# A change to a kernel

A Trainium2 kernel in raw Bass. Each change is traced through the code before it is run; then its result is given, and at the end why.

## The inputs

From the reference program:

~~~python
D_MODEL = 1024
BATCH = 1
SEQ = 512
DEPTH = 2
N_MIXERS = 2
N_NSA_LAYERS = (DEPTH + 1) // 2
N_HGRN_LAYERS = DEPTH // 2
NSA_HEADS = 16
NSA_KV_GROUPS = 4
NSA_GROUP_SIZE = NSA_HEADS // NSA_KV_GROUPS
NSA_HEAD_DIM = D_MODEL // NSA_HEADS
NSA_Q_DIM = NSA_HEADS * NSA_HEAD_DIM
NSA_KV_DIM = NSA_KV_GROUPS * NSA_HEAD_DIM
NSA_IN_DIM = NSA_Q_DIM + 6 * NSA_KV_DIM + 3 * NSA_HEADS
CMP_BLOCK = 32
CMP_STRIDE = 16
SEL_BLOCK = 64
N_SELECT = 8
WINDOW = 512
Q_BLOCK = 32
FORCED_SCORE = 1.0e4
REL_BUCKETS = 32
REL_MAX_DISTANCE = 1024
HGRN_EXPAND = 128
HGRN_HEADS = D_MODEL // HGRN_EXPAND
HGRN_KEY_DIM = HGRN_EXPAND
HGRN_VALUE_DIM = D_MODEL // HGRN_HEADS
HGRN_F_DIM = HGRN_HEADS * HGRN_KEY_DIM
HGRN_IN_DIM = 2 * HGRN_F_DIM + 2 * D_MODEL
HGRN_CHUNK = 32
MOE_GROUPS = 4
MOE_EXPERTS_PER_GROUP = 4
MOE_EXPERTS = MOE_GROUPS * MOE_EXPERTS_PER_GROUP
MOE_TOP_K = 2
MOE_FF = 512
MOE_ROW_BLOCK = 128
NORM_EPS = 1e-6
HEAD_DIM = 64
D_FF = 2752
A_HEADS = 6
A_WIDTH = 384
def setup_inputs(seed=0):
    out = dict(first_inputs(seed))
    for name, value in second_inputs(seed + 1).items():
        if name != "x":
            out[name + "_2"] = value
    return out
def setup_inputs(seed=0):
    import zlib
    import numpy as np
    out = dict(_drawn_inputs(seed))
    spreads = {}
    factors = {'norm_g': 3.33,
     'nsa_q_gain': 8.0,
     'nsa_k_gain': 8.0,
     'nsa_cmp_pe': 6.578,
     'hgrn_lower_bounds': 7.655,
     'hgrn_out_gain': 6.9,
     'ffn1_norm_2': 3.292,
     'rwkv_a0_2': 2.866,
     'rwkv_k_k_2': 8.0,
     'rwkv_k_a_2': 4.81,
     'rwkv_ln_w_2': 5.805,
     'rwkv_ln_b_2': 8.0,
     'rwkv_vres_mu_2': 44.427,
     'rwkv_v0_2': 67.989,
     'dsa_kv_norm_2': 8.0,
     'ffn2_norm_2': 4.671,
     'final_norm_2': 22.117}
    for name, (base, spread) in spreads.items():
        noise = np.random.default_rng([zlib.crc32(name.encode()), seed]).standard_normal(out[name].shape)
        drawn = base * np.exp(spread * noise) if base else spread * noise
        out[name] = jnp.asarray(drawn.astype(out[name].dtype))
    for name, factor in factors.items():
        out[name] = (out[name] * factor).astype(out[name].dtype)
    return out
~~~

## The kernel

This version passes the check below. Parts that the changes do not touch are left out, as marked.

~~~python
from contextlib import ExitStack
from itertools import chain
import numpy as np
import concourse.bass as bass
from concourse import mybir
ALU = mybir.AluOpType
ACT = mybir.ActivationFunctionType
F32 = mybir.dt.float32
F32R = mybir.dt.float32r
I32 = mybir.dt.int32
AX = mybir.AxisListType.X
NEG = -1.0e30
# ... lines 13 to 15 left out
SLOT = 4096
ARENA = 26240
# ... lines 18 to 23 stand in the diff
         ("vmu", 1), ("w0", 6), ("a0", 6), ("lora", 768), ("kk", 6), ("ka", 6), ("rk", 6), ("lnw", 6),
# ... lines 25 to 49 left out
    def mark(self, *key):
        self.n += self.step
        if key:
            self.table[key] = self.n
        return self.sem, self.step
    def also(self, *key):
        self.table[key] = self.n
    def at(self, *key):
        return self.sem, self.table[key] if self.final else 0
# ... lines 59 to 61 left out
    def wait_ge(self, sem, value):
        if value > self.known.get(id(sem), 0):
            self.known[id(sem)] = value
            self.e.wait_ge(sem, value)
    def chain(self):
        self.wait_ge(self.sem, self.n)
class Count:
    def op(self, *args, **kw):
        return self
    then_inc = wait_ge = dma_start = indirect_dma_start = matmul = transpose = activation = op
# ... lines 72 to 81 left out
    def take(self, key, *ends):
        i = self.n % len(self.bufs)
        self.n += 1
        self.place[key], self.before_it[key], self.ends[i] = i, self.ends[i], ends
        return self.bufs[i]
    def buf(self, key):
        return self.bufs[self.place.get(key, 0)]
    def before(self, key):
        return [signal.at(*event) for signal, *event in self.before_it[key]]
# ... lines 91 to 93 left out
def by_halves(x):
    return x.rearrange("p (a b) -> p b a", a=2)
def by_pairs(x):
    return x.rearrange("p (b a) -> p a b", a=2)
def in_halves(x):
    return x.rearrange("p (a b) -> p a b", a=2)
# ... lines 100 to 110 left out
def build(nc, T, out):
    ctx = ExitStack()
    with ctx:
# ... lines 114 to 117 left out
        def both(name, n):
            with nc.sbuf_tensor(name, [128, n], F32) as a:
                pass
            return a, sb(name + "_r", [128, n], F32R)
        slot_bufs = [sb(f"slot{i}", [128, SLOT])[:, :] for i in range(NSLOT)]
        xT = sb("xT", [128, 8, 512])
        hflat, hflat_r = both("hT", 4096)
        hT, hTr = (x[:, :].rearrange("p (k t) -> p k t", k=8) for x in (hflat, hflat_r))
# ... lines 126 to 129 left out
        modv = sb("modv", [128, 4, 24])
# ... lines 131 to 133 left out
        which = sb("which", [128, 32])[:, 0:6]
        arena, arena_r = both("arena", ARENA)
        psum = [ctx.enter_context(nc.psum_tensor(f"ps{i}", [128, 512], F32)) for i in range(8)]
        rdram = nc.dram_tensor("rdram", (16, 640), F32).ap()
        skew = nc.dram_tensor("skew", (16, 128 * 641), F32).ap()
        hrow = nc.dram_tensor("hrow", (512, 1024), F32).ap()
        yrow = [nc.dram_tensor(f"yrow{i}", (NB * 128, 1024), F32).ap() for i in range(2)]
        pe, act, dve, pool = (Engine(sem(f"{n}_done")) for n in ("pe", "act", "dve", "pool"))
        sp = Engine(sem("sp_none"))
        weights_in = [Signal(sem(f"weights_in{i}"), 16) for i in range(NSLOT + 5)]
        consts_in, x_in, inputs_in = (Signal(sem(n), 16) for n in ("consts_in", "x_in", "inputs_in"))
# ... lines 145 to 149 left out
        rows_out = [Signal(sem(f"rows_out{i}"), 16) for i in range(2)]
        combined = [Signal(sem(f"combined{i}"), 16) for i in range(8)]
# ... lines 152 to 167 left out
            def take(self, key, *ends):
                return all_banks.take((self.stage, key), *ends)
            def buf(self, key):
                return all_banks.buf((self.stage, key))
            def before(self, key):
                return all_banks.before((self.stage, key))
# ... lines 174 to 183 left out
            def r(self, *shape):
                self.at += -self.at % 64
                return self.f(*shape, of=arena_r)
            def f(self, *shape, of=arena):
                n = int(np.prod(shape))
                assert self.at + n <= self.end, (self.at, n, self.end)
                ap = of[:, self.at:self.at + n]
                self.at += n
                if len(shape) == 2:
                    ap = ap.rearrange("p (a b) -> p a b", a=shape[0])
                if len(shape) == 3:
                    ap = ap.rearrange("p (a b c) -> p a b c", a=shape[0], b=shape[1])
                return ap
# ... lines 197 to 199 left out
        def cn(name):
            o, w = COFF[name]
            return const[:, o:o + w]
        ident, ones, blk = cn("ident"), cn("ones"), cn("blk")
# ... lines 204 to 262 left out
        def lin3_pe(p, c, ps, pieces, name, count, rh, rl, end, kt=8, ready=None, first=0, stacked=False):
# ... lines 264 to 305 left out
        def tok3_pe(p, c, ps, pieces, name, width, rh, rl, end, ready=None):
# ... lines 307 to 324 left out
        def busy_pe(p, bank, count):
            for _ in range(count):
                p.matmul(bank, ident, const[:, 0:bank.shape[-1]], start=True, stop=True, skip_group_check=True)
# ... lines 328 to 339 left out
        def rms_act(a, name, ps, m, dst, bias=None, split=False):
# ... lines 341 to 476 left out
        early, late = adas[0:4], adas[4:]
# ... lines 478 to 533 left out
        ar = Arena()
        Rb = ar.f(16, 512)
        pre.slices = [(arena[:, 4096 + i * SLOT:4096 + (i + 1) * SLOT], weights_in[NSLOT + i]) for i in range(4)]
        ar = Arena(20480)
        pre.sq, pre.rs, pre.tmp = [ar.f(512), ar.f(512)], ar.f(512), [ar.f(512), ar.f(512)]
# ... lines 539 to 541 left out
        pre.ps = Banks("pre")
# ... lines 543 to 637 left out
        ar = Arena()
        ar.at = 8192
        nsa.hl = Arena().r(8, 512)
        nsa.q = ar.f(8, 512)
        nsa.ks, nsa.kw = ar.f(2, 512), ar.f(2, 512)
# ... lines 643 to 648 left out
        mark = ar.at
# ... lines 650 to 654 left out
        nsa.ps = Banks("nsa")
# ... lines 656 to 851 left out
        ar.at = mark
        att = Stage("att")
        att.scores = ring([ar.f(2, 512) for _ in range(4)])
        att.turned = ring([ar.f(2, 512) for _ in range(3)])
# ... lines 856 to 858 left out
        att.ps = banks(0, 1, 2, 3, 4, 5)
        att.ada = banks(6)
        att.out = banks(7)
        att.lo = arena_r[:, 8192:12288].rearrange("p (k t) -> p k t", k=8)
# ... lines 863 to 981 left out
        def att_dve(v, cuts):
# ... lines 983 to 1022 left out
            def scale(u):
# ... lines 1024 to 1106 left out
        def res_dve(v, m, gate, moe):
            edge(dve, m.name)
            route_early_dve(v, moe)
            for i in range(8):
# ... lines 1111 to 1116 left out
                v.scalar_tensor_tensor(out=in_halves(xT[:, i, :]), in0=by_pairs(m.ps.buf((m.name, "out", i))),
                                       scalar=gate[:, i:i + 1],
                                       in1=in_halves(xT[:, i, :]), op0=ALU.mult, op1=ALU.add).then_inc(*dve.mark(m.name, "out", i))
        def moe_plan(l, resid):
# ... lines 1121 to 1127 left out
            m.first, m.second = banks(3), banks(4)
# ... lines 1129 to 1131 left out
            m.ext = [ar.f(SLOT) for _ in range(4)]
            m.rows = by4(m.ext[2])
            m.lg = ar.f(4, 20)
            m.root, m.rs, m.warm = ar.f(4), ar.f(4), ar.f(1)
# ... lines 1136 to 1142 stand in the diff
            m.row_end = lambda t4, hf: (act if t4 else dve).at(m.name, "row", t4, hf)
# ... lines 1144 to 1152 left out
            m.Lt = arena_r[:, ar.at:ar.at + 1024].rearrange("p (a b) -> p a b", a=8)
            assert ar.at + 1024 <= 5 * 4096
            m.xg = [ar.f(1024) for _ in range(2)]
            m.xh, m.xl = ([hflat_r[:, o:o + 1024] for o in (h, 2048 + h)] for h in (0, 1024))
            m.gsb = [ar.f(512) for _ in range(2)]
            m.spare = arena[:, ar.at:ar.at + 512]
# ... lines 1159 to 1164 stand in the diff
            m.steps = [[(t - 1, part, j) for part in range(2) for j in range(4) if 0 <= t - 1 < NB]
# ... lines 1166 to 1168 left out
            m.w = ring(list(zip(slot_bufs + m.ext[0:3], weights_in)))
            m.ps = Banks(m.name)
            m.yd = yrow[l]
            m.l = l
            return m
        def moe_sp(s, m):
# ... lines 1175 to 1200 left out
            for eng in (pe, act, dve):
                sp.wait_ge(*eng.at(n, "cuts used"))
# ... lines 1203 to 1260 left out
        def moe_pe(p, m):
# ... lines 1262 to 1303 left out
            pe.wait_ge(*dve.at(n, "first block"))
# ... lines 1305 to 1339 left out
            def up(b):
                xh, xl = m.xh[b % 2], m.xl[b % 2]
                for side, end in ((0, (act, n, "silu", b)), (1, (dve, n, "gated", b))):
# ... lines 1343 to 1345 left out
                    for j in range(4):
# ... lines 1347 to 1351 left out
                        for u in range(2):
                            k, cs = 2 * j + u, slice(u * 512, u * 512 + 512)
                            ks = slice(k * 128, k * 128 + 128)
                            p.matmul(bank, xh[:, ks], by_halves(hi[:, cs]), start=k == 0, stop=False, skip_group_check=True)
                            p.matmul(bank, xl[:, ks], by_halves(hi[:, cs]), start=False, stop=False, skip_group_check=True)
                            t = p.matmul(bank, xh[:, ks], by_halves(lo[:, cs]), start=False, stop=k == 7, skip_group_check=True)
# ... lines 1358 to 1364 stand in the diff
                pe.wait_ge(*dve.at(n, "a lo", b))
                for k in range(4):
# ... lines 1367 to 1370 left out
                    ks = slice(k * 128, k * 128 + 128)
                    for hf in range(2):
                        cs = slice(hf * 512, hf * 512 + 512)
                        p.matmul(bank[hf], ah[:, ks], by_halves(hi[:, cs]), start=k == 0, stop=False, skip_group_check=True)
                        p.matmul(bank[hf], al[:, ks], by_halves(hi[:, cs]), start=False, stop=False, skip_group_check=True)
# ... lines 1376 to 1385 stand in the diff
                    up(t - 1)
                if t == 1:
# ... lines 1388 to 1407 stand in the diff
            n = m.name
# ... lines 1409 to 1412 left out
        def route_tile_act(a, m, k):
            n = m.name
            act.wait_ge(*m.resid(k))
            a.activation(m.h[:, k, :], xT[:, k, :], ACT.Identity, scale=Acol[:, m.j, k:k + 1]).then_inc(*act.mark(n, "h", k))
            if k > 1:
                act.wait_ge(*pool.at(n, "sum", k - 2))
            a.activation(m.sq[k % 2], xT[:, k, :], ACT.Square).then_inc(*act.mark(n, "sq", k))
# ... lines 1420 to 1431 left out
        def moe_act(a, m, norm=None, cuts=None):
# ... lines 1433 to 1442 left out
            act.wait_ge(*pe.at(n, "cuts used"))
# ... lines 1444 to 1446 left out
            act.wait_ge(*dve.at(n, "second less first"))
            a.activation(m.w2, m.d, ACT.Exp).then_inc(*act.mark(n, "second exp"))
            act.wait_ge(*dve.at(n, "factor"))
            for t4 in range(1, 4):
                for hf in range(2):
                    act.wait_ge(*pe.at(n, "row", t4, hf))
                    a.activation(m.rows[:, t4, hf * 512:hf * 512 + 512], m.rps.buf((t4, hf)), ACT.Copy,
                                 scale=m.rs[:, t4:t4 + 1]).then_inc(*act.mark(n, "row", t4, hf))
            def turned(b, hf):
                return ps.buf(("x", b, hf)) if b else (m.first if hf else m.second).buf(("x", hf))
            def x_hi(b):
                if b > 1:
                    act.wait_ge(*pe.at(n, "used", b - 2, 1, 3))
# ... lines 1460 to 1468 left out
            def silu(b):
                if b > 1:
                    act.wait_ge(*pe.at(n, "a turned", b - 2))
                act.wait_ge(*pe.at(n, "used", b, 0, 3))
                a.activation(m.gsb[b % 2], ps.buf(("up", b, 0)), ACT.Silu).then_inc(*act.mark(n, "silu", b))
            def y(b):
                act.wait_ge(*pe.at(n, "y", b))
                if b > 1:
                    act.wait_ge(*rows_out[b % 2].at(n, b - 2))
                for hf in range(2):
                    a.activation(m.ysb[b % 2][:, hf * 512:hf * 512 + 512], ps.buf(("y", b, hf)), ACT.Copy) \
                        .then_inc(*act.mark(n, "y", b, hf))
# ... lines 1481 to 1486 stand in the diff
                for i in range(len(m.steps[t])):
# ... lines 1488 to 1498 stand in the diff
                    if i == 9 and t == NB:
# ... lines 1500 to 1516 stand in the diff
                for dt in range(8):
                    norm_act(a, norm, dt)
        def route_early_dve(v, m):
            n = m.name
            shift = modv[:, m.j, 0:8]
            v.tensor_tensor(m.shifts, m.router, shift.unsqueeze(2).to_broadcast([128, 8, 20]), ALU.mult).then_inc(*dve.mark())
            v.tensor_tensor(m.diag, ident.unsqueeze(1).to_broadcast([128, 8, 128]),
                            shift.unsqueeze(2).to_broadcast([128, 8, 128]), ALU.mult).then_inc(*dve.mark(n, "shift diagonal"))
        def moe_dve(v, m, norm=None, cuts=None):
# ... lines 1526 to 1529 left out
            def tt(o, x, y, op, *key):
                dve.chain()
                v.tensor_tensor(o, x, y, op).then_inc(*dve.mark(*key))
            def ts(o, x, s1, s2, op0, op1, *key):
# ... lines 1534 to 1538 left out
            def stt(o, x, s1, y, op0, op1, *key):
                dve.chain()
                v.scalar_tensor_tensor(out=o, in0=x, scalar=s1, in1=y, op0=op0, op1=op1).then_inc(*dve.mark(*key))
# ... lines 1542 to 1583 left out
            for hf in range(2):
                hs = slice(hf * 512, hf * 512 + 512)
                dve.wait_ge(*act.at(n, "shift row", hf))
                dve.wait_ge(*pe.at(n, "row", 0, hf))
                v.scalar_tensor_tensor(out=m.rows[:, 0, hs], in0=m.rps.buf((0, hf)), scalar=m.rs[:, 0:1],
                                       in1=m.shift_row[:, hs], op0=ALU.mult, op1=ALU.add).then_inc(*dve.mark(n, "row", 0, hf))
            bank = m.second.buf("ranks")
            dve.wait_ge(*pe.at(n, "ranks"))
            rank, iota = bank[:, 0:64].rearrange("p (a e) -> p a e", a=4), cn("iota")
# ... lines 1593 to 1599 left out
            v.tensor_tensor_scan(m.end, ones[:, 0:16], m.nb, 0.0, ALU.mult, ALU.add).then_inc(*dve.mark())
# ... lines 1601 to 1615 left out
            for jj in range(2):
                tt(m.Rt[:, 4 * jj:4 * jj + 4, :], m.Rt[:, 4 * jj:4 * jj + 4, :].bitcast(F32),
                   cn("tid").unsqueeze(2).to_broadcast([128, 4, NB + 1]), ALU.mult)
            tt(m.Lt, iota.unsqueeze(1).to_broadcast([128, 8, 128]), m.lo.unsqueeze(2).to_broadcast([128, 8, 128]), ALU.is_equal,
# ... lines 1620 to 1623 left out
            tt(m.cmpb, iota[:, 0:nx].unsqueeze(2).to_broadcast([128, nx, 16]), m.end.unsqueeze(1).to_broadcast([128, nx, 16]),
               ALU.is_ge)
            reduce(m.ebf, m.cmpb, ALU.add)
# ... lines 1627 to 1632 stand in the diff
                reduce(m.sg, m.ex, ALU.add)
                invert(m.sg)
                dve.wait_ge(*act.at(n, "second exp"))
                ts(m.d, m.w2, 1.0, None, ALU.add, None)
                invert(m.d)
                tt(m.w1, m.d, m.sg, ALU.mult)
                tt(m.w2, m.w2, m.w1, ALU.mult, n, "mix weights")
            def turned(b, hf):
                return ps.buf(("x", b, hf)) if b else (m.first if hf else m.second).buf(("x", hf))
            def x_lo(b):
                for hf in range(2):
                    hs = slice(hf * 512, hf * 512 + 512)
                    dve.wait_ge(*act.at(n, "x hi", b, hf))
                    v.tensor_tensor(m.xl[b % 2][:, hs], turned(b, hf), m.xh[b % 2][:, hs].bitcast(F32),
                                    ALU.subtract).then_inc(*dve.mark(n, "x lo", b, hf))
# ... lines 1648 to 1651 left out
            def gated(b):
                dve.wait_ge(*act.at(n, "silu", b))
                dve.wait_ge(*pe.at(n, "used", b, 1, 3))
                v.tensor_tensor(m.gsb[b % 2], m.gsb[b % 2], ps.buf(("up", b, 1)), ALU.mult) \
                    .then_inc(*dve.mark(n, "gated", b))
            for t in range(NB + 2):
# ... lines 1658 to 1661 left out
                for i in range(len(m.steps[t])):
# ... lines 1663 to 1671 left out
                    if i == 7 and t == 1:
# ... lines 1673 to 1705 stand in the diff
        def moe_pool(g, m):
# ... lines 1707 to 1709 left out
            for b in range(1, NB):
                if b > 2:
                    pool.wait_ge(*pe.at(n, "x turned", b - 2, 1))
# ... lines 1713 to 1727 stand in the diff
        ar = Arena()
# ... lines 1729 to 1732 left out
        ar = Arena(4 * 4096)
        hg.R0, hg.rows = ar.f(2, 8, 128), ar.f(2, 8, 128)
        hg.spans = Arena(5 * 4096).r(1024)
        ar = Arena(5 * 4096 + 1024)
        hg.places = ar.f(320)
        hg.after, hg.diag1 = hg.places[:, 0:128], hg.places[:, 288:320]
# ... lines 1739 to 1743 left out
        ar = Arena(ARENA - 4096)
        hg.hi, hg.kx = [ar.r(4, 128) for _ in range(2)], [ar.f(512) for _ in range(2)]
        hg.AT, hg.ke, hg.sq, hg.St = ar.f(512), ar.f(384), ar.f(512), [ar.f(128) for _ in range(3)]
        hg.X = [hflat[:, i * 2048:i * 2048 + 2048] for i in range(2)]
        hg.cuts = Cuts("hgrn", [rows_job(T["hgrn"][i], 512) for i in range(4)]
                       + [tiles_job(T["hgrn"][4 + i]) for i in range(4)])
        hg.ps = Banks("hgrn")
# ... lines 1751 to 1771 left out
        def hg_sums_pe(p, m):
# ... lines 1773 to 1784 stand in the diff
            pe.wait_ge(*act.at("hgrn", "x rows"))
            for t4 in range(4):
# ... lines 1787 to 1808 stand in the diff
            v.tensor_tensor(hg.lb, sm("hl0"), sm("hl1"), ALU.max).then_inc(*dve.mark())
            dve.chain()
            v.tensor_tensor(hg.t1, sm("hl0"), hg.lb, ALU.subtract).then_inc(*dve.mark())
            v.tensor_tensor(hg.t2, sm("hl1"), hg.lb, ALU.subtract).then_inc(*dve.mark("hgrn", "bound less top"))
# ... lines 1813 to 1820 left out
            v.tensor_tensor(hg.oml, hg.t1, hg.oml, ALU.mult).then_inc(*dve.mark("hgrn", "bounds"))
        def hg_proj_pe(p):
# ... lines 1823 to 1829 left out
            p.matmul(bank, ones, m.gsb[0], start=True, stop=True, skip_group_check=True).then_inc(*pe.mark("hgrn", "factor"))
# ... lines 1831 to 1836 left out
            for b in range(2):
                for hf in range(2):
# ... lines 1839 to 1842 left out
                    for h in range(4):
                        t = p.matmul(bank[:, h * 128:h * 128 + 128], hg.R0[:, b, 4 * hf + h, :], ident, start=True, stop=True,
# ... lines 1845 to 1850 left out
            lin3_pe(p, hg.cuts, hg.ps, pieces, ("hgrn", "proj"), 16, hTr, hg.hl, lambda i: (act, "hgrn", "proj", i))
# ... lines 1852 to 1858 stand in the diff
                .then_inc(*act.mark("hgrn", "root"))
            for k in range(8):
                act.wait_ge(*dve.at("hgrn", "whole", k))
                a.activation(hTr[:, k, :], hg_tmp(k), ACT.Identity,
                             bias=modv[:, 2, k:k + 1]).then_inc(*act.mark("hgrn", "x hi", k))
# ... lines 1864 to 1867 left out
            for s_ in range(4):
                hs = slice(4 * (s_ % 2), 4 * (s_ % 2) + 4)
# ... lines 1870 to 1880 left out
                for t4 in range(4):
                    if s_ < 2:
                        bank = by4(hg.ps.buf(("hgrn", "f", s_, t4)))
                        act.wait_ge(*pe.at("hgrn", "f", s_))
                        a.activation(chunk_of(hg.L, hs, t4), bank, ACT.Sigmoid).then_inc(*act.mark())
# ... lines 1886 to 1898 left out
                if s_ > 1:
                    act.wait_ge(*dve.at("hgrn", "f", s_ - 2))
                    a.activation(hg.L[:, hs, :], hg.L[:, hs, :], ACT.Ln).then_inc(*act.mark("hgrn", "log", s_ - 2))
# ... lines 1902 to 1910 left out
        def hg_proj_dve(v):
# ... lines 1912 to 1916 left out
            v.tensor_tensor(by4(m.gsb[0]), ident.unsqueeze(1).to_broadcast([128, 4, 128]),
                            hg.rs.unsqueeze(2).to_broadcast([128, 4, 128]), ALU.mult).then_inc(*dve.mark("hgrn", "factor diagonal"))
# ... lines 1919 to 1933 left out
            for s_ in range(4):
                hs = slice(4 * (s_ % 2), 4 * (s_ % 2) + 4)
                for i in range((1, 3, 0, 0)[s_], 8):
                    cut_lo(v, c, 8 * s_ + i + 3)
                if s_ < 2:
                    for t4 in range(4):
# ... lines 1940 to 1944 left out
                        v.tensor_tensor(x, x, hg.rows[:, 1, hs, :], ALU.mult).then_inc(*dve.mark())
                        v.tensor_tensor(k, k, hg.rows[:, 1, hs, :], ALU.mult).then_inc(*dve.mark())
                        dve.chain()
                        v.tensor_tensor(x, x, hg.rows[:, 0, hs, :], ALU.add).then_inc(*dve.mark("hgrn", "f", s_))
# ... lines 1949 to 1953 left out
                        v.tensor_copy(hg.v[:, hs, t4, :], by4(hg.ps.buf(("hgrn", "v", s_ - 2, t4)))) \
# ... lines 1955 to 1959 left out
        def hg_scan_pe(p):
# ... lines 1961 to 2089 left out
            for s, (t, half) in enumerate(hg.parts):
# ... lines 2091 to 2107 left out
                for k in range(4 * half, 4 * half + 4):
                    ks = slice(k % 4 * 128, k % 4 * 128 + 128)
# ... lines 2110 to 2123 left out
        def hg_scan_act(a):
# ... lines 2125 to 2170 left out
            def roots(g):
                hs = slice(16 * g, 16 * g + 16)
# ... lines 2173 to 2183 left out
            def y_hi(h):
                act.wait_ge(*dve.at("hgrn", "y", h))
                a.activation(hg.Lr[:, h, :], hg.q[:, h, :], ACT.Copy).then_inc(*act.mark("hgrn", "y hi", h))
# ... lines 2187 to 2235 left out
        def hg_scan_dve(v):
# ... lines 2237 to 2276 left out
                v.tensor_copy(hg.St[0], bank[:, 0:128]).then_inc(*dve.mark("hgrn", "S", h, 0))
# ... lines 2278 to 2285 left out
                v.tensor_copy(hg.ss[:, 4 * h:4 * h + 4], hg.misc.buf(("sums", h))[:, 0:4]).then_inc(*dve.mark("hgrn", "sums", h))
            def factors(g):
                hs = slice(16 * g, 16 * g + 16)
                dve.wait_ge(*act.at("hgrn", "roots", g))
                v.reciprocal(hg.ss[:, hs], hg.ss[:, hs]).then_inc(*dve.mark("hgrn", "factors", g))
            def y(h):
                dve.wait_ge(*pool.at("hgrn", "gated", h))
                dve.wait_ge(*pe.at("hgrn", "spread", h))
                v.scalar_tensor_tensor(out=hg.q[:, h, :], in0=hg.q[:, h, :], scalar=sm("out_gain"),
                                       in1=hg.misc.buf(("spread", h)), op0=ALU.mult, op1=ALU.mult) \
                    .then_inc(*dve.mark("hgrn", "y", h))
            def y_lo(h):
                dve.wait_ge(*act.at("hgrn", "y hi", h))
                v.tensor_tensor(hg.ktr[:, h, :], hg.q[:, h, :], hg.Lr[:, h, :].bitcast(F32), ALU.subtract) \
                    .then_inc(*dve.mark("hgrn", "y lo", h))
# ... lines 2301 to 2359 left out
                g.tensor_tensor(k, k, hg.ke, ALU.mult).then_inc(*pool.mark("hgrn", "ke", h))
# ... lines 2361 to 2368 left out
                g.tensor_tensor(hg.q[:, h, :], hg.q[:, h, :], hg.g[:, h, :], ALU.mult).then_inc(*pool.mark("hgrn", "gated", h))
# ... lines 2370 to 2515 left out
        def mix_plan(l):
# ... lines 2517 to 2560 left out
            early, late = slot_bufs[1], slot_bufs[0]
# ... lines 2562 to 2640 left out
        def mix_proj_pe(p, m):
# ... lines 2642 to 2646 left out
            for s, i in enumerate(m.order):
# ... lines 2648 to 2667 left out
                elif s == 11:
# ... lines 2669 to 2672 left out
                    for t4 in range(4):
                        ts = slice(t4 * 128, t4 * 128 + 128)
# ... lines 2675 to 2681 left out
        def mix_proj_act(a, m):
            n, c = m.name, m.cuts
            side = index_act(a, m)
            for s in range(len(m.order) + 2):
                first, second = mix_cuts(m, s)
                for i in first:
                    cut_hi(a, c, i)
                if 0 < s <= len(m.order):
                    i = m.order[s - 1]
                    if i is None:
                        for t4 in range(4):
                            act.wait_ge(*pe.at(n, "tok"))
                            a.activation(m.rv[:, t4, :], m.ps.buf((n, "tok", t4))[:, 0:256], ACT.Identity,
                                         scale=rs_col[:, t4:t4 + 1]).then_inc(*act.mark(n, "tok", t4))
# ... lines 2696 to 2735 left out
        def mix_proj_dve(v, m):
# ... lines 2737 to 2767 left out
            for s in range(len(m.order) + 3):
                first, second = mix_cuts(m, s)
# ... lines 2770 to 2942 left out
        def index_act(a, m):
            n = m.name
            u = 0
            for qt in range(1, 4):
                w = (qt + 1) * 128
                for h in range(8):
# ... lines 2949 to 2953 left out
                    a.activation(m.rel[u % 2][:, 0:w], m.ps.buf(("index", qt, h))[:, 0:w], ACT.Relu,
                                 scale=0.125 * 8 ** -0.5).then_inc(*act.mark(n, "relu", qt, h))
# ... lines 2956 to 3123 left out
            def take(key, *end):
                bank = ps.take(key, *end)
                for e in ps.before(key):
                    pe.wait_ge(*e)
                return bank
# ... lines 3129 to 3234 left out
            def tt(o, x, y, op, *key):
                dve.chain()
                v.tensor_tensor(o, x, y, op).then_inc(*dve.mark(*key))
# ... lines 3238 to 3307 left out
            def take(what, end):
                bank = [m.cps.take((what, i, r), end(r)) for r in range(2)]
                for r in range(2):
                    for e in m.cps.before((what, i, r)):
                        pe.wait_ge(*e)
                return bank
# ... lines 3314 to 3436 left out
            def take(key, *end):
                bank = ps.take(key, *end)
                for e in ps.before(key):
                    pe.wait_ge(*e)
                return bank
# ... lines 3442 to 3533 left out
        PARTS = [(j, ks, t) for j in range(2) for ks in ((4, 5, 6, 7), (3, 0, 1, 2)) for t in range(4)]
# ... lines 3535 to 3703 left out
        fin.ps = Banks("fin")
# ... lines 3705 to 3935 left out
    m1 = _rows(a["moe_w1"]).reshape(32, 1, 128, 4096)
    m3 = _rows(a["moe_w3"]).reshape(32, 1, 128, 4096)
    m2 = _rows(a["moe_w2"]).reshape(32, 1, 128, 4096)
# ... lines 3939 to 4009 left out
~~~

## The check

Each version is built for the chip and then run in the instruction-level simulator with its race detector on. The run must end, and the outputs must be finite and agree with the reference within bounds. A version can fail by a data race, a semaphore race, a deadlock, NaN or inf, wrong values, a read of memory that it has not written, or a refusal by the build. The simulator fills memory that was never written with NaN and refuses most reads of bytes that still belong to an earlier tile. The race detector takes semaphore waits and drains, with what follows from them, as order. Queue order serves between TensorE's matmuls and transposes, except in the row-tile case below; on another engine it does not order a compute instruction's write after an earlier compute instruction's read, whatever the distance. It also counts as data races, when nothing orders them, two engines on one PSUM bank and 32-partition quadrant, reads included; two matmuls from different row tiles of one tiling mode into one bank and quadrant; and two Pool instructions in which different Q7 cores both read or both write the same 16 partitions, the cores being counted from each operand's start partition. A wait on an engine's compute instruction covers its earlier compute instructions. Most reads of SBUF or PSUM bytes last written under another tensor's name are refused, padding included.

## Change 1, to the kernel above

~~~diff
--- before.py
+++ after.py
@@ -18,6 +18,8 @@
 AEND = ARENA - 2048
 NB = 23
 NE = 16
+TAIL = 2
+NG = NB - TAIL
 SMALL = [("c", 8), ("ada_b", 96), ("norm_g", 32), ("q_gain", 1), ("k_gain", 3), ("pe_k", 32), ("pe_v", 32),
          ("w2k", 128), ("w2v", 128), ("hl0", 8), ("hl1", 8), ("out_gain", 1),
          ("router", 2 * 160), ("f1n", 16), ("mixn", 16), ("f2n", 16), ("finn", 8), ("mu", 20),
@@ -1136,7 +1138,10 @@
             m.mx, m.ex, m.sg, m.oh = ar.f(4), ar.f(4, 4), ar.f(4), ar.f(4, 4)
             m.el, m.eq, m.count, m.fresh = ar.f(4, 4), ar.f(4, 4), ar.f(16), ar.f(16)
             m.o1, m.o2, m.prod = ar.f(4, 4), ar.f(4, 4), ar.f(4, 16)
-            m.m1, m.m2, m.w1, m.w2, m.d = ar.f(4), ar.f(4), ar.f(4), ar.f(4), ar.f(4)
+            m.m1, m.m2, m.w12, m.d = ar.f(4), ar.f(4), ar.f(8), ar.f(4)
+            m.w1, m.w2, m.kept = m.w12[:, 0:4], m.w12[:, 4:8], ar.f(8)
+            m.late, m.lo1, m.late_lo, m.late_w = ar.f(TAIL, 8), ar.f(8), ar.f(TAIL, 8), ar.f(TAIL, 8)
+            m.spot_lo, m.spot_w, m.share = ar.f(TAIL, 4), ar.f(TAIL, 4), ar.f(TAIL)
             m.H, m.pk = ar.f(2, 64), ar.f(2, 64)
             m.in_blocks, m.in_first = ar.f(8), ar.f(4)
             m.M16, m.nb, m.end, m.jump = ar.f(64), ar.f(16), ar.f(16), ar.f(16)
@@ -1159,6 +1164,13 @@
             assert ar.at + 512 <= 5 * 4096 + 1024
             m.ah, m.al = [ar.r(512) for _ in range(2)], [ar.r(512) for _ in range(2)]
             m.ysb = [ar.f(1024) for _ in range(2)]
+            m.spot_r = [ar.r(512) for _ in range(TAIL)]
+            m.spot = m.xg[(NB - 2) % 2].rearrange("p (a b) -> p a b", a=4 * TAIL)
+            m.picked = [m.ext[2][:, i * 1024:i * 1024 + 1024] for i in range(4)] + m.xg \
+                + [hflat[:, o:o + 1024] for o in (1024, 3072)]
+            m.sums = [m.ext[0][:, i * 1024:i * 1024 + 1024] for i in range(4)]
+            m.yh, m.yl = ([arena_r[:, o + i * 1024:o + i * 1024 + 1024] for i in range(TAIL)]
+                          for o in (SLOT, SLOT + 2048))
             cut_r = [arena_r[:, 3 * SLOT:3 * SLOT + 2048], arena_r[:, 3 * SLOT + 2048:4 * SLOT],
                      wbuf_r[:, 0:2048], wbuf_r[:, 2048:4096]]
             m.pairs = ring([(x[:, 0:1024], x[:, 1024:2048]) for x in cut_r])
@@ -1358,7 +1370,7 @@
                         t.then_inc(*pe.mark(n, "used", b, side, j))
             def down(b):
                 ah, al = m.ah[b % 2], m.al[b % 2]
-                bank = [ps.take(("y", b, hf), (act, n, "y", b, hf)) for hf in range(2)]
+                bank = [ps.take(("y", b, hf), (act, n, "y", b, hf) if b < NG else (dve, n, "y lo", b)) for hf in range(2)]
                 for hf in range(2):
                     for e in ps.before(("y", b, hf)):
                         pe.wait_ge(*e)
@@ -1376,10 +1388,34 @@
                         t = p.matmul(bank[hf], ah[:, ks], by_halves(lo[:, cs]), start=False, stop=k == 3, skip_group_check=True)
                     t.then_inc(*pe.mark(n, "used", b, 2, k))
                 pe.also(n, "y", b)
+            def turn_spots():
+                bank = [ps.take(("spot", i), (act, n, "spot", i)) for i in range(TAIL)] + [ps.take("share", (act, n, "share"))]
+                pe.wait_ge(*pool.at(n, "spots"))
+                for i in range(TAIL):
+                    for e in ps.before(("spot", i)):
+                        pe.wait_ge(*e)
+                    for t4 in range(4):
+                        t = p.transpose(bank[i][:, t4 * 128:t4 * 128 + 128], m.spot[:, 4 * i + t4, :], ident)
+                    t.then_inc(*pe.mark(n, "spot turned", i))
+                for e in ps.before("share"):
+                    pe.wait_ge(*e)
+                for i in range(TAIL):
+                    for t4 in range(4):
+                        t = p.matmul(bank[TAIL][:, i:i + 1], m.spot[:, 4 * i + t4, :], m.spot_w[:, i, t4:t4 + 1],
+                                     start=i == 0 and t4 == 0, stop=t4 == 3, skip_group_check=True)
+                t.then_inc(*pe.mark(n, "share"))
+            def put(bank, i, dt, first):
+                ks = slice(dt * 128, dt * 128 + 128)
+                pe.wait_ge(*dve.at(n, "y lo", NG + i))
+                p.matmul(bank, m.yh[i][:, ks], by_halves(m.spot_r[i]), start=first, stop=False, skip_group_check=True)
+                return p.matmul(bank, m.yl[i][:, ks], by_halves(m.spot_r[i]), start=False, stop=i == TAIL - 1,
+                                skip_group_check=True)
             index()
             for t in range(NB + 2):
                 if 1 < t < NB:
                     turn_x(t)
+                if t == NB:
+                    turn_spots()
                 if 1 <= t - 2 < NB - 1:
                     turn_a(t - 2)
                 if 0 <= t - 1 < NB:
@@ -1388,20 +1424,21 @@
                     turn_x(1)
                 if 0 <= t - 2:
                     down(t - 2)
-            out = [[ps.take(("out", hf, i), (dve, n, "out" if hf else "half", 2 * i + 1)) for i in range(4)] for hf in range(2)]
-            for hf in range(2):
-                for i in range(4):
-                    for e in ps.before(("out", hf, i)):
+            out = [ps.take(("out", dt), (dve, n, "out", dt)) for dt in range(8)]
+            for dt in range(6):
+                for e in ps.before(("out", dt)):
+                    pe.wait_ge(*e)
+                put(out[dt], 0, dt, True)
+            for dt in range(8):
+                if dt > 5:
+                    for e in ps.before(("out", dt)):
                         pe.wait_ge(*e)
-            busy_pe(p, out[0][0], 12)
-            for t4 in range(4):
-                pe.wait_ge(*dve.at(n, "mixed", t4))
-                for dt in range(8):
-                    o = dt % 2 * 256 + t4 % 2 * 128
-                    p.transpose(out[t4 // 2][dt // 2][:, o:o + 128], m.ext[t4][:, dt * 128:dt * 128 + 128], ident) \
-                        .then_inc(*pe.mark(n, "turned", t4, dt))
-                if t4 < 3:
-                    busy_pe(p, out[1][3][:, 384:512], 4)
+                    put(out[dt], 0, dt, True)
+                for t4 in range(4):
+                    pe.wait_ge(*dve.at(n, "mixed", t4))
+                    p.matmul(out[dt][:, t4 * 128:t4 * 128 + 128], m.sums[t4][:, dt * 128:dt * 128 + 128], ident, start=False,
+                             stop=False, is_transpose=True, skip_group_check=True)
+                put(out[dt], 1, dt, False).then_inc(*pe.mark(n, "turned", dt))
             if m.l == 0:
                 hg_sums_pe(p, m)
         def route_early_act(a, m):
@@ -1481,6 +1518,25 @@
             def y_out(b):
                 act.wait_ge(*act.at(n, "y", b, 1))
                 a.dma_start(m.yd[b * 128:b * 128 + 128, :], m.ysb[b % 2]).then_inc(*rows_out[b % 2].mark(n, b))
+            def spots():
+                for i in range(TAIL):
+                    act.wait_ge(*pe.at(n, "spot turned", i))
+                    a.activation(in_halves(m.spot_r[i]), by_pairs(ps.buf(("spot", i))), ACT.Copy) \
+                        .then_inc(*act.mark(n, "spot", i))
+                act.wait_ge(*pe.at(n, "share"))
+                a.activation(m.share, ps.buf("share")[:, 0:TAIL], ACT.Copy).then_inc(*act.mark(n, "share"))
+            def y_hi(b):
+                act.wait_ge(*pe.at(n, "y", b))
+                act.wait_ge(*dve.at(n, "lo", NB - 1, 2, 3))
+                act.wait_ge(*act.at(n, "share"))
+                for hf in range(2):
+                    a.activation(m.yh[b - NG][:, hf * 512:hf * 512 + 512], ps.buf(("y", b, hf)), ACT.Copy,
+                                 scale=m.share[:, b - NG:b - NG + 1]).then_inc(*act.mark(n, "y hi", b, hf))
+            def weighted(t4):
+                y0 = m.picked[2 * t4]
+                act.wait_ge(*pool.at(n, "kept"))
+                act.wait_ge(*combined[2 * t4].at(n))
+                a.activation(y0, y0, ACT.Copy, scale=m.kept[:, t4:t4 + 1]).then_inc(*act.mark(n, "weighted", t4))
             for t in range(NB + 2):
                 if t == 0:
                     x_hi(0)
@@ -1488,11 +1544,13 @@
                     piece = next(ahead, None)
                     if piece is not None:
                         moe_hi(a, m, piece)
-                    if i == 0 and t > 2:
+                    if i == 0 and 2 < t < NG + 3:
                         y(t - 3)
                     if i == (6 if t == 1 else 1) and t < NB:
                         x_hi(t)
-                    if i == 2 and t > 2:
+                    if i == 1 and t == NB:
+                        spots()
+                    if i == (1 if t == NG + 2 else 2) and 2 < t < NG + 3:
                         y_out(t - 3)
                     if i == 2 and 1 < t <= NB:
                         a_hi(t - 2)
@@ -1500,17 +1558,14 @@
                         a_hi(t - 1)
                     if i == 4 and 0 < t <= NB:
                         silu(t - 1)
-            y(NB - 1)
-            y_out(NB - 1)
+            y_hi(NG)
+            for t4 in range(4):
+                weighted(t4)
+            y_hi(NB - 1)
             for i in range(4 if m.l else 3):
                 cut_hi(a, cuts, i)
             if m.l == 0:
                 hg_bounds_act(a)
-            act.wait_ge(*dve.at(n, "mix weights"))
-            for t4 in range(4):
-                y0 = m.ext[t4][:, 0:1024]
-                act.wait_ge(*combined[2 * t4].at(n))
-                a.activation(y0, y0, ACT.Copy, scale=m.w1[:, t4:t4 + 1]).then_inc(*act.mark(n, "weighted", t4))
             if m.l == 0:
                 hg_squares_act(a, m)
             if norm is not None:
@@ -1627,6 +1682,7 @@
             ts(m.ebf, m.ebf, NE - 1.0, None, ALU.min, None)
             copy(m.ebi, m.ebf, n, "experts")
             def mix_weights():
+                stt(m.in_blocks, m.hi, NG - 0.5, m.in_blocks, ALU.is_lt, ALU.mult)
                 ts(m.in_blocks, m.in_blocks, 128.0, None, ALU.mult, None)
                 copy(m.slot_i, m.in_blocks)
                 dve.wait_ge(*act.at(n, "group exp"))
@@ -1673,33 +1729,37 @@
                         gated(0)
                     if i == 8 and t <= NB:
                         gated(t - 1)
-            mix_weights()
+                    if i == 10 and t == 2:
+                        mix_weights()
+            def y_lo(b):
+                for hf in range(2):
+                    hs = slice(hf * 512, hf * 512 + 512)
+                    dve.wait_ge(*act.at(n, "y hi", b, hf))
+                    v.scalar_tensor_tensor(out=m.yl[b - NG][:, hs], in0=ps.buf(("y", b, hf)), scalar=m.share[:, b - NG:b - NG + 1],
+                                           in1=m.yh[b - NG][:, hs].bitcast(F32), op0=ALU.mult, op1=ALU.subtract) \
+                        .then_inc(*dve.mark(n, "y lo", b))
+            def mixed(t4):
+                y0, y1 = m.picked[2 * t4:2 * t4 + 2]
+                dve.wait_ge(*act.at(n, "weighted", t4))
+                dve.wait_ge(*combined[2 * t4 + 1].at(n))
+                v.scalar_tensor_tensor(out=m.sums[t4], in0=y1, scalar=m.kept[:, 4 + t4:5 + t4], in1=y0, op0=ALU.mult, op1=ALU.add) \
+                    .then_inc(*dve.mark(n, "mixed", t4))
+            def onto(dt):
+                dve.wait_ge(*pe.at(n, "turned", dt))
+                v.scalar_tensor_tensor(out=xT[:, dt, :], in0=ps.buf(("out", dt)), scalar=modv[:, m.j, 16 + dt:17 + dt],
+                                       in1=xT[:, dt, :], op0=ALU.mult, op1=ALU.add).then_inc(*dve.mark(n, "out", dt))
+            y_lo(NG)
+            for t4 in range(4):
+                mixed(t4)
+            y_lo(NB - 1)
             for i in range(4 if m.l else 3):
                 cut_lo(v, cuts, i)
             if m.l == 0:
                 hg_bounds_dve(v)
-            def mixed(t4):
-                y0, y1 = m.ext[t4][:, 0:1024], m.ext[t4][:, 1024:2048]
-                dve.wait_ge(*act.at(n, "weighted", t4))
-                dve.wait_ge(*combined[2 * t4 + 1].at(n))
-                v.scalar_tensor_tensor(out=y0, in0=y1, scalar=m.w2[:, t4:t4 + 1], in1=y0, op0=ALU.mult, op1=ALU.add) \
-                    .then_inc(*dve.mark(n, "mixed", t4))
-            def onto(hf, dt):
-                ts = slice(256 * hf, 256 * hf + 256)
-                dve.wait_ge(*pe.at(n, "turned", 2 * hf + 1, dt | 1))
-                v.scalar_tensor_tensor(out=xT[:, dt, ts], in0=ps.buf(("out", hf, dt // 2))[:, dt % 2 * 256:dt % 2 * 256 + 256],
-                                       scalar=modv[:, m.j, 16 + dt:17 + dt], in1=xT[:, dt, ts], op0=ALU.mult, op1=ALU.add) \
-                    .then_inc(*dve.mark(n, "out" if hf else "half", dt))
-            mixed(0)
-            mixed(1)
             for dt in range(8):
-                onto(0, dt)
-            mixed(2)
-            mixed(3)
-            for dt in range(8):
+                onto(dt)
                 if norm is not None and dt > 1:
                     norm_dve(v, norm, dt - 2)
-                onto(1, dt)
             if norm is not None:
                 norm_dve(v, norm, 6)
                 norm_dve(v, norm, 7)
@@ -1713,15 +1773,43 @@
                 g.indirect_dma_start(m.xg[b % 2], None, hrow,
                                      bass.IndirectOffsetOnAxis(ap=m.idx[:, b:b + 1], axis=0)) \
                     .then_inc(*gathered[b % 2].mark(n, b))
-            pool.wait_ge(*dve.at(n, "mix weights"))
-            pool.wait_ge(*pe.at(n, "y", NB - 1))
+            spots_pool(g, m)
             for i in range(2):
-                pool.wait_ge(*rows_out[i].at(n, NB - 1 - (NB - 1 - i) % 2))
+                pool.wait_ge(*rows_out[i].at(n, NG - 1 - (NG - 1 - i) % 2))
+            pool.wait_ge(*pe.at(n, "x turned", NB - 1, 1))
+            pool.wait_ge(*pe.at(n, "share"))
+            pool.wait_ge(*pe.at(n, "used", NG, 1, 3))
+            pool.wait_ge(*dve.at(n, "lo", NG - 1, 2, 3))
             for i in range(8):
                 jj, t4 = i % 2, i // 2
-                g.indirect_dma_start(m.ext[t4][:, jj * 1024:jj * 1024 + 1024], None, m.yd,
+                g.indirect_dma_start(m.picked[i], None, m.yd,
                                      bass.IndirectOffsetOnAxis(ap=m.sl_i[jj][:, t4:t4 + 1], axis=0)) \
                     .then_inc(*combined[i].mark(n))
+        def spots_pool(g, m):
+            n, iota = m.name, cn("iota")
+            def both(x):
+                return x.unsqueeze(1).to_broadcast([128, TAIL, 8])
+            def tt(o, x, y, op, *key):
+                pool.chain()
+                g.tensor_tensor(o, x, y, op).then_inc(*pool.mark(*key))
+            pool.wait_ge(*dve.at(n, "mix weights"))
+            for i in range(TAIL):
+                g.tensor_scalar(m.late[:, i, :], m.hi, float(NG + i), None, ALU.is_equal).then_inc(*pool.mark())
+            g.tensor_scalar(m.lo1, m.lo, 1.0, None, ALU.add).then_inc(*pool.mark())
+            g.tensor_scalar(m.kept, m.hi, NG - 0.5, None, ALU.is_lt).then_inc(*pool.mark())
+            tt(m.late_lo, m.late, both(m.lo1), ALU.mult)
+            tt(m.late_w, m.late, both(m.w12), ALU.mult)
+            tt(m.kept, m.kept, m.w12, ALU.mult, n, "kept")
+            tt(m.spot_lo, m.late_lo[:, :, 0:4], m.late_lo[:, :, 4:8], ALU.add)
+            tt(m.spot_w, m.late_w[:, :, 0:4], m.late_w[:, :, 4:8], ALU.add)
+            pool.chain()
+            g.tensor_scalar(m.spot_lo, m.spot_lo, 1.0, None, ALU.subtract).then_inc(*pool.mark())
+            pool.wait_ge(*pe.at(n, "x turned", NB - 2, 1))
+            pool.chain()
+            for i in range(TAIL):
+                for t4 in range(4):
+                    g.tensor_scalar(m.spot[:, 4 * i + t4, :], iota, m.spot_lo[:, i, t4:t4 + 1], None, ALU.is_equal) \
+                        .then_inc(*pool.mark(n, "spots"))
         hg = Stage("hgrn")
         hg.hl = Arena(ARENA - 4096).r(8, 512)
         hg.root, hg.rs = tiny[:, 44:48], tiny[:, 48:52]
@@ -1773,12 +1861,11 @@
             bank = hg.ps.take("rows", (act, "hgrn", "x rows"))
             for e in hg.ps.before("rows"):
                 pe.wait_ge(*e)
-            for hf, ts in enumerate((slice(0, 256), slice(256, 512))):
-                for k in range(8):
-                    c = k % 4 * 32
-                    pe.wait_ge(*act.at("hgrn", "x sq", k, hf))
-                    p.matmul(bank[c:c + 32, ts], ones[:, 0:32], hg_sq(m, k, hf), start=k < 4, stop=k > 3,
-                             skip_group_check=True).then_inc(*pe.mark("hgrn", "x sums", k, hf))
+            for k in range(8):
+                c = k % 4 * 32
+                pe.wait_ge(*act.at("hgrn", "x sq", k))
+                p.matmul(bank[c:c + 32, :], ones[:, 0:32], hg_sq(m, k), start=k < 4, stop=k > 3,
+                         skip_group_check=True).then_inc(*pe.mark("hgrn", "x sums", k))
             bank = hg.ps.take("sums", (act, "hgrn", "root"))
             for e in hg.ps.before("sums"):
                 pe.wait_ge(*e)
@@ -1787,22 +1874,20 @@
                 t = p.matmul(bank[:, t4:t4 + 1], m.gsb[1][:, t4 * 128:t4 * 128 + 128], corners, start=True, stop=True,
                              skip_group_check=True)
             t.then_inc(*pe.mark("hgrn", "x col"))
-        def hg_sq(m, k, hf):
-            o = k % 2 * 512 + hf * 256
-            return m.xg[k // 2 % 2][:, o:o + 256]
+        def hg_sq(m, k):
+            o = k % 2 * 512
+            return m.xg[k // 2 % 2][:, o:o + 512]
         def hg_bounds_act(a):
             act.wait_ge(*dve.at("hgrn", "bound less top"))
             a.activation(hg.t1, hg.t1, ACT.Exp).then_inc(*act.mark())
             a.activation(hg.t2, hg.t2, ACT.Exp).then_inc(*act.mark("hgrn", "bound exp"))
             a.activation(hg.root, eps[:, 0:1].to_broadcast([128, 4]), ACT.Sqrt).then_inc(*act.mark())
         def hg_squares_act(a, m):
-            for hf, done in enumerate(("half", "out")):
-                for k in range(8):
-                    if k > 3:
-                        act.wait_ge(*pe.at("hgrn", "x sums", k - 4, hf))
-                    act.wait_ge(*dve.at(m.name, done, k))
-                    a.activation(hg_sq(m, k, hf), xT[:, k, hf * 256:hf * 256 + 256], ACT.Square) \
-                        .then_inc(*act.mark("hgrn", "x sq", k, hf))
+            for k in range(8):
+                if k > 3:
+                    act.wait_ge(*pe.at("hgrn", "x sums", k - 4))
+                act.wait_ge(*dve.at(m.name, "out", k))
+                a.activation(hg_sq(m, k), xT[:, k, :], ACT.Square).then_inc(*act.mark("hgrn", "x sq", k))
         def hg_tmp(k):
             return moes[0].spare if k % 2 else moes[0].gsb[1]
         def hg_bounds_dve(v):
@@ -1852,7 +1937,7 @@
             edge(pe, "hgrn scan")
         def hg_proj_act(a):
             c, m = hg.cuts, moes[0]
-            act.wait_ge(*pe.at("hgrn", "x sums", 7, 1))
+            act.wait_ge(*pe.at("hgrn", "x sums", 7))
             a.activation(m.gsb[1], hg.ps.buf("rows"), ACT.Copy).then_inc(*act.mark("hgrn", "x rows"))
             act.wait_ge(*pe.at("hgrn", "x col"))
             a.activation(hg.root, hg.ps.buf("sums")[:, 0:4], ACT.Sqrt, scale=1.0 / 1024, bias=eps) \
~~~

### Trace

1. The hunks in order.
 - Constants: `TAIL = 2`, `NG = NB - TAIL`, so NB 23, NG 21.
 - moe_plan small tiles: `m.w12` replaces w1 and w2; adds kept, late, lo1, late_lo, late_w, spot_lo, spot_w, share.
 - moe_plan large tiles: new `m.spot_r`; `m.spot` over an xg; `m.picked` over ext[2], both xg and two parts of hflat; `m.sums` over ext[0]; yh and yl over arena_r from SLOT.
 - moe_pe: down's bank end events for b >= 21; turn_spots; put; eight output banks instead of two sets of four.
 - moe_act: spots, y_hi, weighted; y and y_out stop at block 20.
 - moe_dve: mix_weights moves to t == 2; y_lo is added; mixed and onto are rewritten.
 - moe_pool: combine gathers start under new waits; spots_pool is added.
 - hg: squares and sums go over 512 columns, without halves.

2. Space. Small tiles: kept 8, late 16, lo1 8, late_lo 16, late_w 16, spot_lo 8, spot_w 8 and share 2 add 82 words. The Lt assert guards that region. Large tiles: `m.spot_r` adds 1024 words. The spare assert bounds spare's start at 21504 - 512 = 20992. From there ah and al take 2048, ysb 2048 and spot_r 1024, which ends at 26112, below ARENA 26240 by 512 bytes per partition. The arena's end for this plan is in a left out line, so the sum closes only against ARENA.

3. Banks. `out` takes eight banks in rotation. Each has `ps.before` waits before its first put: dt 0..5 in the first loop, dt 6 and 7 in the second. The y banks of blocks 21 and 22 end with `(dve, n, "y lo", b)`. y_lo marks both halves with the same key, so the table holds the later one. That DVE mark follows ACT's reads, because y_lo waits on "y hi" for each half. Could a put to bank dt need y lo of block 22, whose bank it is waiting for? Block 21's y lo comes from DVE before mixed, and block 22's after it. Put 0 needs only block 21. For dt = 0 the second loop needs mixed, which precedes y_lo(22) on DVE without depending on PE's outputs. No cycle shows in the printed lines.

4. Accumulation. `put(out[dt], 0, dt, True)` starts the bank with first set. It writes all 512 columns, so the is_transpose matmuls with start=False follow written bits. The Trainium skill's PSUM page says that a transpose of 1- or 2-byte elements never accumulates. These operands are F32, and that page's exception does not name fp32. The page does not settle whether an fp32 one adds, so a small doubt stays here.

5. Weight slots reused by ext. `m.w = ring(list(zip(slot_bufs + m.ext[0:3], weights_in)))` has NSLOT + 3 entries. Three weights per block give 69. The value of NSLOT is not printed. With NSLOT = 4 the ring would have 7 and, if the weights are taken block by block in part order, ext[2] would hold indices congruent to 6, the last being 62, which would be block 20 part 2. Pool's wait `dve.at(n, "lo", NG - 1, 2, 3)` is exactly block 20 part 2. ext[1] last holds 68, block 22 part 2, which matches y_hi's wait on `"lo", NB - 1, 2, 3`. ext[0] last holds 67, and sums are written after y_lo(NG), hence after that same wait. So counted, these three agree with a seven-slot ring.

6. xg. `m.spot` lies on xg[(21) % 2] = xg[1]. Block 21's gather was there; spots_pool waits for `"x turned", NB - 2, 1`. picked[4] is xg[0], whose last reader is turn_x(22), closed by `pe.at(n, "x turned", NB - 1, 1)`. picked[5] is xg[1], read by turn_spots both as transposes and in the share matmuls, closed by `pe.at(n, "share")`.

7. hflat. The plan reads `m.xh, m.xl = ([hflat_r[:, o:o + 1024] for o in (h, 2048 + h)] for h in (0, 1024))`. For h = 0, xh[0] is 0:1024 and xh[1] is 2048:3072. For h = 1024, xl[0] is 1024:2048 and xl[1] is 3072:4096. `[hflat[:, o:o + 1024] for o in (1024, 3072)]` therefore makes picked[6] the bytes of xl[0], and picked[7] those of xl[1]. `both` places hflat and hflat_r over the same memory.
 Who reads them last? `xh, xl = m.xh[b % 2], m.xl[b % 2]`. up(21) reads xh[1] and xl[1]; up(22) reads xh[0] and xl[0]. In the PE loop at t = 22: turn_x(22), turn_a(20), up(21), down(20). At t = 23: turn_spots, turn_a(21), up(22), down(21).
 Does Pool wait for up(22) before gather i = 6? Its waits, one by one:
 - rows_out for blocks 19 and 20: y(20) needs pe "y" 20, from down(20) at t = 22, before up(22).
 - "x turned" 22: t = 22.
 - "share": at the head of t = 23, before up(22).
 - `pe.at(n, "used", NG, 1, 3)`: the last matmul of up(21).
 - DVE "lo" 20, 2, 3: a weight cut for block 20, which cannot depend on the PE finishing up(22).
 On other engines spots_pool adds only mix weights and "x turned" 21. None covers `"used", 22, 1, 3`.

8. Could an intermediate gather impose the missing order? Pool's loop `for i in range(8)` issues `g.indirect_dma_start(m.picked[i], None, m.yd, ...)` with no wait between trips, and gathers 0..5 do not depend on up(22) finishing. So gather 6 writes columns 1024:2048 of hflat while `p.matmul(bank, xl[:, ks], by_halves(hi[:, cs]), ...)` for b = 22 reads the same columns, and the last of these reads is not ordered with it. The "used" 21 wait is enough for xl[1] (picked[7]) and would be for xh[1], but not for xl[0]. If the gather lands first, PE would also read bytes written under the name hflat through hflat_r, with wrong contents.

9. Remaining places. weighted(t4) waits combined[2*t4] and "kept"; mixed waits combined[2*t4+1]. kept's 0:4 and 4:8 columns match w12. spot_w is complete before "spots", which share's matmuls wait for. `m.share` is written by ACT and read by DVE after "y hi", which ACT issued after its own wait on "share". The hg squares at xg come after DVE "out" k, hence after all mixed reads. Its new wait `"x sums", k - 4` covers the reuse of four places. The final act wait becomes `"x sums", 7`, in line with the new marks.

10. Weighing. The riskiest access is certain: gather 6 over xl[0] against the end of up(22), with no wait joining them on any schedule. The race detector works from semaphore order, so it should report this as soon as both are seen. A refusal over the tensor name is the second possible face of the same fault, and the fp32 transpose accumulation of step 4 is a lesser doubt met later. The forecast is a data race.

Verdict before the run: it fails with a data race (chance of passing: 5 in 100).

### Result

The version failed with a data race.

~~~text
RaceCondition: Single-core race (core 0)
WRITE(hT) without proper synchronization with prior op READ(hT_r) which is PE instruction #3953, but this WRITE is only synchronized with PE instructions through #3933. The current op is SDMA packets on SWDGE queue 0 (qPoolDynamic) engines 0,1,2,3,4,5,6,7,8,9,10,11,12,13,14,15 (#28 on engine 0).
Prior Instruction I-5977 :  PE Matmult out=[dt.float32@ps3_set:[[512, 128], [1, 512]]] in=[dt.float32r@arena_r_set+12288:[[26240, 128], [1, 256], [256, 2]], dt.float32r@hT_r_set+1024:[[4096, 128], [1, 128]]] start_tensor_calc=False stop_tensor_calc=False tile_size=(128, 128) tile_position=(0, 0) 
Current Instruction I-37946 :  PL DMACopy out=[dt.float32@hT_set+1024:[[4096, 128], [1, 1024]]] in=[dt.float32@yrow0_set:[[1024, 2944], [1, 1024]], dt.int32@arena_set+17364:[[26240, 128], [1, 1]], R[Pool_last_index_37944]] queue=qPoolDynamic mode=Copy oob_is_err=True cce_op=AluOpType.bypass single_packet=False ant_dge_precooked=False  update:S[combined6]+=16
~~~

## Trying a fix

Steps 7 and 8 found it. The message's `hT_set+1024`, 1024 columns wide on `combined6`, is `picked[6]`; PE #3953, reading `hT_r_set+1024`, is a matmul of `up(22)` on `xl[0]`, past #3933. Both halves of buffer 1 end with `up(21)`, already awaited, so `picked[6]` belongs on `xh[1]`, columns 2048:3072.

~~~diff
--- before.py
+++ after.py
@@ -1168,5 +1168,5 @@
             m.spot = m.xg[(NB - 2) % 2].rearrange("p (a b) -> p a b", a=4 * TAIL)
             m.picked = [m.ext[2][:, i * 1024:i * 1024 + 1024] for i in range(4)] + m.xg \
-                + [hflat[:, o:o + 1024] for o in (1024, 3072)]
+                + [hflat[:, o:o + 1024] for o in (2048, 3072)]
             m.sums = [m.ext[0][:, i * 1024:i * 1024 + 1024] for i in range(4)]
             m.yh, m.yl = ([arena_r[:, o + i * 1024:o + i * 1024 + 1024] for i in range(TAIL)]
~~~

Gathers 6 and 7 now cover `xh[1]` and `xl[1]`, whose last printed readers are the matmuls of `up(21)`; the wait on `"used", NG, 1, 3` covers both, and `up(22)` keeps buffer 0 to itself. Space and counts stay the same, and the Pool gains no wait that could close a cycle. The remaining risks are faults the race hid: fp32 transposes adding onto open banks, and left-out cut buffers or edges that meet the moved tiles. A pass is likelier than not. Chance of passing: 85 in 100.

The patched version passed the check.

The pass confirms, for the check and with the left-out lines included, that columns 2048:3072 and 3072:4096 of hT are free behind Pool's waits; the patched version was not run on a chip. The patch cures the fault: one destination moves, no wait is added, and nothing of the change is given up. The hazards that the forecast feared in left-out cut buffers and edges did not show. The printed gathers show no other place to mend.

## Why change 1 failed

What decides is that a DMA write must be ordered, by semaphore waits or drains and what follows from them, after every earlier read of its bytes by an engine. The rule comes from the check and its message. The Trainium skill's architecture page calls unsynced concurrent access to the same memory a real hazard, so a chip could multiply y rows in place of block 22's low part. Before the change the combine gathers wrote only `m.ext` and so never touched hT.

The trace in hindsight. The forecast was right. Step 7 decided it, by running the PE loop at t = 22 and 23 and comparing each Pool wait with `up(22)`; step 8 then ruled out help from earlier gathers. Both hold. The recount agrees: 82 words of small tiles, 26112 against 26240, rows_out for blocks 20 and 19, and 69 weights. Step 5 rests on a guess, "With NSLOT = 4", since NSLOT is not printed, and on weights taken block by block in part order, which no printed line shows; step 2 and the weight-cut wait in step 7 touch left-out lines. The patched version keeps the fp32 transposes doubted in step 4 and the banks of step 3. Its pass settles both for the check, and neither for the chip.

To carry over. When a late gather is given a double-buffered operand's bytes, work out from the block's parity which block reads that half last, and check that the issuer's waits cover that block's last read and do not stop at an earlier one.
